# A change to a kernel

A Trainium2 kernel in Tile. Each change is traced through the code before it is run; then its result is given, and at the end why.

## The inputs

From the reference program:

~~~python
D_MODEL = 1024
BATCH = 1
SEQ = 128
DEPTH = 2
DEC_BATCH = 1
DEC_SEQ = 512
PAST_LEN = 256
GRID_W = 64
N_AB = (DEPTH + 1) // 2
N_C = DEPTH // 2
D_FF = 4 * D_MODEL
EPS = 1e-6
ROPE_BASE = 10000.0
Q_BLOCK = 128
H_A = 4
DK_A = D_MODEL // 16
DV_A = D_MODEL // 8
GK_RANK = 16
GATE_NORM = 16.0
GLA_CHUNK = 64
H_B = 8
KV_B = 2
G_B = H_B // KV_B
D_B = 64
WINDOW = 128
WIN_BLOCK = 128
AB_SPLITS = (H_A * DK_A, H_A * DK_A, H_A * DV_A, H_A * DV_A, 2 * GK_RANK, H_B * D_B, KV_B * D_B, KV_B * D_B)
AB_IN = 2 * H_A * DK_A + 2 * H_A * DV_A + 2 * GK_RANK + H_B * D_B + 2 * KV_B * D_B
MIX_AB = H_A * DV_A + H_B * D_B
H_C = 16
NOPE_C = 64
ROPE_C = 32
V_C = 64
Q_LORA = 384
KV_LORA = 256
DOWN_C = Q_LORA + KV_LORA + ROPE_C
kernel_name = 'bidir_hybrid_gla_swa_mla_dit_step'
~~~

The reference program's inputs, by name, type and shape:

~~~text
x_prompt: float32 [1, 128, 1024]
x_sample: float32 [1, 512, 1024]
state_gla_fwd: float32 [1, 1, 4, 64, 128]
state_gla_bwd: float32 [1, 1, 4, 64, 128]
cache_swa_k: float32 [1, 1, 256, 2, 64]
cache_swa_v: float32 [1, 1, 256, 2, 64]
cache_mla_ckv: float32 [1, 1, 256, 256]
cache_mla_kr: float32 [1, 1, 256, 32]
c: float32 [1, 1024]
c_ctx: float32 [1024]
w_mod: float32 [2, 1024, 6144]
b_mod: float32 [2, 6144]
g_norm: float32 [2, 4, 1024]
w_ff1: float32 [2, 1024, 4096]
w_ff2: float32 [2, 4096, 1024]
w_in_ab: float32 [1, 1024, 2336]
w_gk_f: float32 [1, 16, 256]
b_gk_f: float32 [1, 256]
w_gk_b: float32 [1, 16, 256]
b_gk_b: float32 [1, 256]
g_gla: float32 [1, 128]
swa_sink: float32 [1, 8]
w_out_ab: float32 [1, 1024, 1024]
w_mla_down: float32 [1, 1024, 672]
g_mla_q: float32 [1, 384]
g_mla_kv: float32 [1, 256]
w_mla_uq: float32 [1, 384, 1536]
w_mla_ukv: float32 [1, 256, 2048]
w_mla_o: float32 [1, 1024, 1024]
~~~

## The kernel

This version passes the check below. Parts that the changes do not touch are left out, as marked.

~~~python
import math
from contextlib import ExitStack
from itertools import chain
import numpy as np
import concourse.bass as bass
import concourse.tile as tile
from concourse import mybir
from concourse._compat import with_exitstack
F32 = mybir.dt.float32
R = mybir.dt.float32r
U8 = mybir.dt.uint8
BF = mybir.dt.bfloat16
ACTF = mybir.ActivationFunctionType
# ... lines 14 to 16 left out
P = 128
D = 1024
KD = 8
NS = 4
NT = 5
T = 640
DFF = 4096
EPS = 1e-6
HA = 4
HB = 8
HC = 16
CTX = 256
NEG = -1.0e30
LEVELS = (128, 64, 32, 16, 8, 4, 2)
# ... lines 31 to 38 stand in the diff
MODP = 500
PVP = 150
OA = 2
QR = 1
EARLY = ((0, 0),)
EV = (0,)
MLA_PLAN = dict(kc=1.5, uq=0.3, half=0.3, gen=-0.38, ghi=0.18, glo=0.62, glate=0.81, max=0.46, exp=1.08, div=1.11, tr=1.34,
                hi=1.56, lo=2.41, pv=3.11, of=0.29, oadd=0.39, olate=0.41, uw=1.19, small=0.92, last=0.51)
def shape_constants():
# ... lines 48 to 55 left out
    for n, b in enumerate(LEVELS):
        same = (i[:, None] // b) == (i[None, :] // b)
# ... lines 58 to 67 left out
    def angles(nf):
        inv = (np.float32(10000.0) ** (-np.arange(nf, dtype=np.float32) / np.float32(nf))).astype(np.float32)
# ... lines 70 to 78 left out
    for r0 in range(0, P, 16):
        ax = r0 // 16 % 2
        for hf in range(2):
            r = slice(r0 + hf * 8, r0 + hf * 8 + 8)
            tab[r, 0] = cs[:, ax].T
            tab[r, 1] = (sn if hf else -sn)[:, ax].T
# ... lines 85 to 87 left out
def kernel_body(ctx: ExitStack, tc: tile.TileContext, I, O, dbg=None, stop=None):
    nc = tc.nc
    v, s, g, pe, sy = nc.vector, nc.scalar, nc.gpsimd, nc.tensor, nc.sync
    const = ctx.enter_context(tc.tile_pool(name="const", bufs=1))
    ring = ctx.enter_context(tc.tile_pool(name="ring", bufs=12))
    rawp = ctx.enter_context(tc.tile_pool(name="rawp", bufs=3))
    hp = ctx.enter_context(tc.tile_pool(name="hp", bufs=1))
    small = ctx.enter_context(tc.tile_pool(name="small", bufs=8))
    dram = ctx.enter_context(tc.tile_pool(name="dram", bufs=1, space=bass.MemoryType.DRAM))
    Hh = hp.tile([P, KD, T], R, name="Hh")
    Hl = hp.tile([P, KD, T], R, name="Hl")
    ident = const.tile([P, P], F32, name="ident")
    sy.dma_start(out=ident, in_=I["k_ident"])
# ... lines 101 to 103 left out
    gdr = dram.tile([2, 2, 2, D], F32, name="gdr")
    xdr = [dram.tile([NT, P, D], F32, name=f"xdr{i}") for i in range(3)]
# ... lines 106 to 109 left out
    def f32(ap):
        return ap.bitcast(F32)
    def gpair(out, in0, in1, op):
        g.tensor_tensor(out=out, in0=in0, in1=in1, op=op)
    def split(hi, lo, src, sub=v.tensor_tensor):
        s.copy(out=hi, in_=src)
        sub(out=lo, in0=src, in1=f32(hi), op=ALU.subtract)
    def mm3(out, a, b, first, last):
        (ah, al), (bh, bl) = a, b
        pe.matmul(out, lhsT=ah, rhs=bh, start=first, stop=False)
        pe.matmul(out, lhsT=ah, rhs=bl, start=False, stop=False)
        pe.matmul(out, lhsT=al, rhs=bh, start=False, stop=last)
    def wtile(shape, dmas, alloc=None):
        n = int(np.prod(shape[1:]))
        raw = rawp.tile([P, 1024], F32, tag="raw", name="raw")
        hi, lo = (alloc() if alloc else ring.tile([P, 1024], R, tag="w", name="wt") for _ in range(2))
        def view(t):
            ap = t[:, 0:n]
            if len(shape) == 3:
                ap = ap.rearrange("p (a b) -> p a b", b=shape[2])
            return ap
        dmas(view(raw))
        split(hi[:, 0:n], lo[:, 0:n], raw[:, 0:n])
        return view(hi), view(lo)
# ... lines 134 to 148 left out
        sy.dma_start(out=gn[0:64], in_=I["g_norm"].rearrange("l i (k p) -> (l i k) p", p=P))
        sy.dma_start(out=gn[64:80], in_=I["b_mod"][0, 0:2 * D].rearrange("(k p) -> k p", p=P))
        cr = sp.tile([16, P], F32, name="cr")
        sy.dma_start(out=cr[0:8], in_=I["c_ctx"].rearrange("(k p) -> k p", p=P))
        sy.dma_start(out=cr[8:16], in_=I["c"].rearrange("o (k p) -> (o k) p", p=P))
# ... lines 154 to 158 left out
        ps = pp.tile([P, 512], F32, tag="md", name="ps")
# ... lines 160 to 175 left out
    def mod_part(l, parts, ps, bank, mr, gr, halved=False):
# ... lines 177 to 218 left out
    def mod_steps(l, parts, rp, pp, tag, ps):
        halved = len(parts) == 1
        w = I["w_mod"][l]
        for x in range(KD // 2 if halved else KD):
            raw = rp.tile([P, 2, 1024], F32, tag="mraw", name="mraw", bufs=2)
# ... lines 224 to 234 left out
        xn = rawp.tile([P, D], F32, tag="raw", name="xn")
        mod_part(l, parts, ps, lambda name: pp.tile([P, 512], F32, tag=tag, name=name), xn[:, 0:512], xn[:, 512:1024], halved)
    def mod_visits(l, parts, np_, pp):
        def bank(name):
            return pp.tile([P, 512], F32, tag="md", name=name)
        def raws(what):
            out = []
            for tag, (k, p) in zip(("xt", "xn", "hf", "mx"), what):
                raw = np_.tile([P, D], F32, tag=tag, name="mraw", bufs=2)
# ... lines 244 to 246 left out
        ps = bank("psmod")
# ... lines 248 to 259 left out
            xs = np_.tile([P, D], F32, tag="mx", name="mh", bufs=2)
            v.tensor_copy(out=xs[0:64, 0:512], in_=ps[64:128])
            v.tensor_tensor(out=ps[0:64], in0=ps[0:64], in1=xs[0:64, 0:512], op=ALU.add)
        xn = np_.tile([P, D], F32, tag="mx", name="mp", bufs=2)
        mod_part(l, parts, ps, bank, xn[:, 0:512], xn[:, 512:1024])
        yield
    def rstd_of(src, n, np_):
        junk = np_.tile([P, n], BF, tag="junk", name="junk", bufs=1)
# ... lines 268 to 273 left out
    def load_x(i, t, np_, xbufs=2):
        xt = np_.tile([P, D], F32, tag="xt", name="xt", bufs=xbufs)
        sy.dma_start(out=xt, in_=xsrc(i, t))
        return xt
    def pre(l, half, t, xt, np_, pp):
        q = 1 if t < NS else 0
        rs = rstd_of(xt, D, np_)
        xn = np_.tile([P, D], F32, tag="xn", name="xn", bufs=2)
        v.tensor_scalar_mul(xn, xt, rs)
        ps = [pp.tile([P, 4, P], F32, tag="h", name="pst") for _ in range(2)]
        for k in range(KD):
            pe.transpose(ps[k // 4][:, k % 4, :], xn[:, k * P:(k + 1) * P], ident)
        f = np_.tile([P, KD, P], F32, tag="hf", name="hf", bufs=2)
        G, S = gmod[l, half], mod[l]
        for k in range(KD):
            if k >= 4:
                s.activation(out=f[:, k, :], in_=ps[1][:, k - 4, :], func=ACTF.Identity,
                             scale=G[:, k, q:q + 1], bias=S[:, 3 * half, k, q:q + 1])
            else:
                v.tensor_scalar(f[:, k, :], ps[0][:, k, :], G[:, k, q:q + 1], S[:, 3 * half, k, q:q + 1],
                                op0=ALU.mult, op1=ALU.add)
        ts = slice(t * P, (t + 1) * P)
        for a in (0, 4):
            s.copy(out=Hh[:, a:a + 4, ts], in_=f[:, a:a + 4])
        gpair(Hl[:, 0:4, ts], f[:, 0:4], f32(Hh[:, 0:4, ts]), ALU.subtract)
        v.tensor_tensor(out=Hl[:, 4:8, ts], in0=f[:, 4:8], in1=f32(Hh[:, 4:8, ts]), op=ALU.subtract)
    def start(sp, pp):
# ... lines 301 to 307 left out
        def load_mod(c):
            k0, k1 = spans[c]
            n = (k1 - k0) * P
            raw = sp.tile([P, 2, KD, 256], F32, tag="mraw", name="mraw", bufs=3)
# ... lines 312 to 315 left out
        def load_a(k):
# ... lines 317 to 319 left out
            hi, lo = wtile([P, 2, 288], dm)
            return [(hi[:, i, :], lo[:, i, :]) for i in range(2)]
        mraw = [load_mod(0)]
        for t, xt in enumerate(xts):
# ... lines 324 to 326 left out
                ps = pp.tile([P, 512], F32, tag="st", name="pst")
# ... lines 328 to 336 left out
        pa = [pp.tile([P, 512], F32, tag="st", name="pa") for _ in range(NT)]
        pf = [pp.tile([P, 512], F32, tag="st", name="pf") for _ in range(2)]
# ... lines 339 to 367 left out
        for c in range(5):
            if c < 4:
                condition(c + 1)
            for k in range(*spans[c]):
                for t in range(NT):
                    ts = slice(t * P, (t + 1) * P)
# ... lines 374 to 380 left out
    def post(l, w, t, src, gate, i, np_):
        q = 1 if t < NS else 0
        xt = load_x(i, t, np_)
        rs = rstd_of(src, D, np_)
        v.scalar_tensor_tensor(out=src, in0=src, scalar=rs, in1=gate[:, q, :], op0=ALU.mult, op1=ALU.mult)
        (gpair if t < NS else v.tensor_tensor)(out=xt, in0=xt, in1=src, op=ALU.add)
        sy.dma_start(out=xdst(i + 1, t), in_=xt)
        return xt
    def load_gate(l, w, np_):
        gt = np_.tile([P, 2, D], F32, tag="gate", name="gate", bufs=1)
        for q in range(2):
            sy.dma_start(out=gt[:, q, :], in_=gdr[l, w, q].partition_broadcast(P))
        return gt
    def tok_steps(w_tiles, ncol, consume, pp, groups=((0, 1), (2, 3), (4,)), tag="mm"):
        for grp in groups:
            pss = [pp.tile([P, 512], F32, tag=tag, name="pst") for _ in grp]
            for k in range(KD):
                for t, ps in zip(grp, pss):
                    ts = slice(t * P, (t + 1) * P)
                    mm3(ps[:, 0:ncol], (Hh[:, k, ts], Hl[:, k, ts]), w_tiles[k], k == 0, k == KD - 1)
            for t, ps in zip(grp, pss):
                consume(t, ps[:, 0:ncol])
            yield
    def tok_groups(*a, **kw):
        for _ in tok_steps(*a, **kw):
            pass
    def w_tok(w, c0, n, per=2, alloc=None):
        out = []
        for k in range(0, KD, per):
            hi, lo = wtile([P, per, n], lambda r, k=k: sy.dma_start(out=r, in_=rows(w, k, per)[:, :, c0:c0 + n]),
                           alloc)
            out += [(hi[:, i, :], lo[:, i, :]) for i in range(per)]
        return out
    def w_feat(w, c0):
        return wtile([P, KD, P], lambda r: sy.dma_start(out=r, in_=rows(w, 0, KD)[:, :, c0:c0 + P]))
    def feat_mm(wt, consume, pp, parts=(0, 1), TG=TG):
        hi, lo = wt
        for a in parts:
            c0, c1 = TG[a]
            ps = pp.tile([P, 512], F32, tag="mm", name="psf")
            for k in range(KD):
                mm3(ps[:, 0:c1 - c0], (hi[:, k, :], lo[:, k, :]), (Hh[:, k, c0:c1], Hl[:, k, c0:c1]), k == 0, k == KD - 1)
            consume(a, c0, c1, ps[:, 0:c1 - c0])
    def hid_tile(np_):
        return np_.tile([P, 2, T], R, tag="hid", name="hid", bufs=6)
    def out_weights(load, ks, alloc=None):
        wt = {}
        for k in ks:
            for n in range(2):
                hi, lo = wtile([P, 2, 512], lambda r: load(r, k, n), alloc if k == 6 else None)
                for i in range(2):
                    wt[k + i, n] = hi[:, i, :], lo[:, i, :]
        return wt
    def out_ahead(load, pp, acc, ts):
        wt = out_weights(load, (0, 2))
        for t in ts:
            for n in range(2):
                ps = pp.tile([P, 512], F32, tag="mm", name="pso")
                for k in range(4):
                    mm3(ps, (Hh[:, k, t * P:(t + 1) * P], Hl[:, k, t * P:(t + 1) * P]), wt[k, n], k == 0, k == 3)
                s.copy(out=acc[t][:, n * 512:(n + 1) * 512], in_=ps)
        return wt
    def out_proj(l, load, np_, pp, gate, accs, ahead=None):
        def alloc():
            return hid_tile(np_).rearrange("p a b -> p (a b)")
        begun = ()
        if ahead:
            wt, begun = ahead
        else:
            wt = out_weights(load, (0, 2))
        wt.update(out_weights(load, (4, 6), alloc))
        for t in range(NT):
            ts = slice(t * P, (t + 1) * P)
            pss = [pp.tile([P, 512], F32, tag="mm", name="pso") for _ in range(2)]
            k0 = 4 if t in begun else 0
            for k in range(k0, KD):
                for n in range(2):
                    mm3(pss[n], (Hh[:, k, ts], Hl[:, k, ts]), wt[k, n], k == k0, k == KD - 1)
            acc = begun[t] if k0 else accs(t)
            for n in range(2):
                c = slice(n * 512, n * 512 + 512)
                if k0:
                    v.tensor_tensor(out=acc[:, c], in0=pss[n], in1=acc[:, c], op=ALU.add)
                else:
# ... lines 465 to 531 stand in the diff
            v.tensor_tensor(out=lo, in0=x, in1=f32(hi), op=ALU.subtract)
        def squares_of(ps, x, hi, lo):
            s.activation(out=x, in_=ps, func=ACTF.Relu)
# ... lines 535 to 561 stand in the diff
            return raw
        def operand(src):
            o = ring.tile([P, 1024], R, tag="w", name="wo")
# ... lines 565 to 573 stand in the diff
                ps = pp.tile([P, 512], F32, tag=tag, name="psw")[:, 0:n]
                for k in range(hk):
                    mm3(ps, A[k], B[k], k == 0, k == hk - 1)
                return ps
            def add(o, ps, x):
                v.tensor_tensor(out=o, in0=ps, in1=x, op=ALU.add)
            p1 = out(operand(a11), B11, "mm")
            s.copy(out=c12, in_=p1)
            p2 = out(operand(a12), B21, "h")
            add(c11, p2, c12)
            squares(c11, h0[:, 0, t1], h0[:, 1, t1])
            v.tensor_tensor(out=sm, in0=a21, in1=a22, op=ALU.add)
            v.tensor_tensor(out=a21, in0=a11, in1=a21, op=ALU.subtract)
            v.tensor_tensor(out=a11, in0=sm, in1=a11, op=ALU.subtract)
            p6 = out(operand(a11), TS["T2"], "mm")
            add(c12, p6, c12)
            p7 = out(operand(a21), TS["T3"], "h")
            add(c21, p7, c12)
            p5 = out(operand(sm), TS["T1"], "mm")
            add(c22, p5, c21)
            squares(c22, h1[:, 0, t2], h1[:, 1, t2])
            add(c12, p5, c12)
            v.tensor_tensor(out=a12, in0=a12, in1=a11, op=ALU.subtract)
            p3 = out(operand(a12), B22, "h")
            add(c12, p3, c12)
            squares(c12, h0[:, 0, t2], h0[:, 1, t2])
# ... lines 600 to 620 stand in the diff
            if e < last:
                for c in range(2):
                    ns = slice(c * 512, (c + 1) * 512)
                    wt = {}
                    for k in range(0, nf, 2):
# ... lines 626 to 632 stand in the diff
                        if e == 0:
# ... lines 634 to 639 stand in the diff
                for t in range(NT):
                    pss = [pp.tile([P, 512], F32, tag="mm", name="ps2") for _ in range(2)]
                    for k in range(nf):
                        for c in range(2):
                            ns = slice(c * 512, (c + 1) * 512)
                            mm3(pss[c], lhs(k, t), (wts[k][0][:, ns], wts[k][1][:, ns]), k == 0, k == nf - 1)
# ... lines 646 to 652 stand in the diff
        nl = len(LEVELS)
        gmask = ap.tile([P, nl, P], U8, name="gmask")
        diag2 = ap.tile([P, P], F32, name="diag2")
        gmf = rawp.tile([P, nl + 1, P], F32, tag="raw", name="raw")
        sy.dma_start(out=gmf, in_=I["k_gmask"])
        g.tensor_copy(out=gmask, in_=gmf[:, 0:nl])
        g.tensor_copy(out=diag2, in_=gmf[:, nl])
        x0 = f32(ring.tile([P, 1024], R, tag="w", name="x0"))
        x1 = f32(ring.tile([P, 1024], R, tag="w", name="x1"))
        tri = x0[:, 0:256].rearrange("p (d n) -> p d n", d=2)
        sy.dma_start(out=tri, in_=I["k_tri"])
        rope = bp.tile([P, NS, 2, 2, 16], F32, name="rope")
        sy.dma_start(out=rope, in_=I["k_rope_b"])
        wgk = x0[0:33, 256:768]
        g.memset(wgk, 0.0)
        sy.dma_start(out=wgk[0:16, 0:256], in_=I["w_gk_f"][0])
        sy.dma_start(out=wgk[16:32, 256:512], in_=I["w_gk_b"][0])
        sy.dma_start(out=wgk[32:33, 0:256], in_=I["b_gk_f"])
        sy.dma_start(out=wgk[32:33, 256:512], in_=I["b_gk_b"])
# ... lines 672 to 675 left out
        sy.dma_start(out=S_f[0], in_=I["state_gla_fwd"][0, 0].rearrange("(p r) d e -> (r d) p e", r=2))
        sy.dma_start(out=S_b[3], in_=I["state_gla_bwd"][0, 0].rearrange("(p r) d e -> (r d) p e", r=2))
        gcol = ap.tile([P, 1], F32, name="gcol")
        sy.dma_start(out=gcol, in_=I["g_gla"].rearrange("o e -> e o"))
        kr = bp.tile([P, 7, P], F32, name="kr")
        vt = bp.tile([P, 7, P], F32, name="vt")
        sy.dma_start(out=kr[:, 5:7, :], in_=I["cache_swa_k"][0, 0].rearrange("(t p) h d -> p t (h d)", p=P))
        sy.dma_start(out=vt[:, 5:7, :], in_=I["cache_swa_v"][0, 0].rearrange("(t p) h d -> p t (h d)", p=P))
        bT = ap.tile([P, 2, 2, T], F32, name="bT")
        def rope_tok(out, src, t, nh, tmp_pool):
            xv = src.rearrange("p (h a f j) -> p h a f j", h=nh, a=2, f=2)
            ov = out.rearrange("p (h a f j) -> p h a f j", h=nh, a=2, f=2)
            tmp = tmp_pool.tile([P, 2, nh, 2, 16], F32, tag=f"rt{nh}", name="rt", bufs=1)
            def tab(i):
                return rope[:, t, i].unsqueeze(1).to_broadcast([P, nh, 2, 16])
            for f in range(2):
                v.tensor_tensor(out=ov[:, :, :, f, :], in0=xv[:, :, :, f, :], in1=tab(0), op=ALU.mult)
                v.tensor_tensor(out=tmp[:, f], in0=xv[:, :, :, 1 - f, :], in1=tab(1), op=ALU.mult)
            v.tensor_tensor(out=ov[:, :, :, 0, :], in0=ov[:, :, :, 0, :], in1=tmp[:, 0], op=ALU.subtract)
            v.tensor_tensor(out=ov[:, :, :, 1, :], in0=ov[:, :, :, 1, :], in1=tmp[:, 1], op=ALU.add)
        los = {}
        def use_a(t, ps):
# ... lines 698 to 701 left out
            else:
                s.copy(out=kr[:, t, :], in_=ps[:, 0:128])
                sy.dma_start(out=O["new_cache_swa_k"][0, 0].rearrange("s h d -> s (h d)"), in_=kr[:, t, :])
            s.copy(out=vt[:, t, :], in_=ps[:, 128:256])
# ... lines 706 to 708 left out
        def lows(pp):
# ... lines 710 to 712 left out
            for t in range(NT):
                src = pt[32 * t:32 * t + 32, 0:P] if t < NS else pt[0:32, P:2 * P]
                v.tensor_copy(out=loT[0:32, t * P:(t + 1) * P], in_=src)
        def decays(t, pp):
            pz = pp.tile([P, 512], F32, tag="gm", name="psz")
            pe.matmul(pz, lhsT=loT[:, t * P:(t + 1) * P], rhs=wgk, start=True, stop=True)
            x = f32(ring.tile([P, 1024], R, tag="w", name="ld"))
            lds[t], e = x[:, 0:512], x[:, 512:1024]
            s.activation(out=e, in_=pz, func=ACTF.Abs)
            s.activation(out=e, in_=e, func=ACTF.Exp, scale=-1.0)
            s.activation(out=e, in_=e, func=ACTF.Ln, bias=1.0)
            v.scalar_tensor_tensor(out=lds[t], in0=pz, scalar=0.0, in1=e, op0=ALU.min, op1=ALU.subtract)
        def sums(t, pp):
            ts = slice(t * P, (t + 1) * P)
# ... lines 727 to 731 left out
            s.activation(out=bT[:, :, :, ts], in_=pb.rearrange("p (d q n) -> p d q n", d=2, q=2), func=ACTF.Copy, scale=1.0 / 16.0)
# ... lines 733 to 751 left out
        def use_b(a, c0, c1, ps, f=0):
# ... lines 753 to 758 left out
        for (c0, c1), ps in zip(TG, pf):
# ... lines 760 to 773 left out
    def gla_levels(A, p, pp, ap):
        qT, kT, bT, gmask = (A[n] for n in ("qT", "kT", "bT", "gmask"))
        AT = A["AT", p]
        def scores(Q, K, use):
            for n0, n1 in ((0, 4), (4, 5)):
                ps = pp.tile([P, 2, 4, P], F32, tag="w2", name="psA")
                for n in range(n0, n1):
                    for r in range(2):
                        rs, ts = slice(r * 64, r * 64 + 64), slice(n * P, (n + 1) * P)
# ... lines 783 to 789 left out
        for li, B in enumerate(LEVELS):
# ... lines 791 to 797 left out
            rb = bb[:, :, 1, 0:1].to_broadcast([P, nb, h])
# ... lines 799 to 808 left out
    def gla_states(A, p, pp, ap):
# ... lines 810 to 823 left out
        for d in range(2):
            ns = ((0, 1, 2, NS), (3, 2, 1, NS))[d]
# ... lines 826 to 835 left out
            for i, n in enumerate(ns):
                st = ap.tile([P, P], F32, tag="st", name="st", bufs=12) if i < 3 else ap.tile([P, P], F32, tag="stp", name="stp", bufs=2)
# ... lines 838 to 846 left out
    def gla_out(A, p, pp, ap):
# ... lines 848 to 852 left out
        for n0, nn in ((0, NS), (NS, 1)):
            bank = [pp.tile([P, 512], F32, tag="mm", name="pso") for _ in range(2 if nn > 1 else 1)]
# ... lines 855 to 861 left out
            for n in range(n0, min(n0 + nn, NS)):
                ts = slice(n * P, (n + 1) * P)
# ... lines 864 to 923 left out
        for _, _, fn, a in sorted(plan, key=lambda x: x[:2]):
            fn(*a)
    def swa_keys(A, pp, ap):
        kr = A["kr"]
        raw = rawp.tile([P, 1024], F32, tag="raw", name="raw")
        bandf = raw[:, 0:256].rearrange("p (a n) -> p a n", a=2)
        sy.dma_start(out=bandf, in_=I["k_band"])
# ... lines 931 to 935 left out
        sy.dma_start(out=sink, in_=I["swa_sink"][0].partition_broadcast(P))
        kh = [ring.tile([P, 1024], R, tag="w", name="kh")[:, 0:7 * P] for _ in range(2)]
        kl = [ring.tile([P, 1024], R, tag="w", name="kl")[:, 0:7 * P] for _ in range(2)]
        ps = pp.tile([P, KD, P], F32, tag="w2", name="psk")
# ... lines 940 to 948 left out
    def swa(A, pp, sp, ap, side):
# ... lines 950 to 960 left out
        bank = pp.tile([P, 512], F32, tag="mm", name="psov")
        qs, Ps, PTs, Ss, outs = {}, {}, {}, {}, {}
        def queries(t):
            ps = pp.tile([P, 8, P], F32, tag="w2", name="psq")[:, 0:4]
# ... lines 965 to 973 left out
        def scores(t, h):
# ... lines 975 to 977 left out
            ps = pp.tile([P, 1024], F32, tag="w2", name="pss")
            s.copy(out=ps[:, n:n + 1], in_=sink[:, h:h + 1])
            for o, k0, w in segs:
# ... lines 981 to 983 left out
                for i, (mo, mi) in enumerate(ms):
                    pe.matmul(ps[:, mo:mo + P], lhsT=idr, rhs=band[:, mi], start=False, stop=i == len(ms) - 1)
            Ss[t, h] = ps, n
        def soft_max(t, h):
            ps, n = Ss[t, h]
            st = small.tile([P, 2], F32, tag="sm", name="sm")
            v.tensor_reduce(out=st[:, 0:1], in_=ps[:, 0:n + 1], axis=AX.X, op=ALU.max, negate=True)
            Ss[t, h] = ps, n, st
        def soft_exp(t, h):
            ps, n, st = Ss[t, h]
            if h % 4 == 0:
                if (t, h // 4) in EARLY:
                    Ps[t, h // 4] = [f32(ring.tile([P, 1024], R, tag="w", name="Pr")) for _ in range(4)]
# ... lines 997 to 999 left out
            s.activation(out=Ps[t, h // 4][h % 4][:, 0:n + 1], in_=ps[:, 0:n + 1], func=ACTF.Exp, bias=st[:, 0:1], accum_out=st[:, 1:2])
        def soft_div(t, h):
            _, n, st = Ss.pop((t, h))
            p = Ps[t, h // 4][h % 4][:, 0:n]
            v.reciprocal(st[:, 1:2], st[:, 1:2])
            g.tensor_scalar(p, p, st[:, 1:2], 1.0, op0=ALU.mult, op1=ALU.mult)
        def trans(t, kv, b):
            if (t, kv) not in PTs and (t, kv) in EARLY:
                r = [f32(ring.tile([P, 1024], R, tag="w", name="PTr")) for _ in range(2)]
                PTs[t, kv] = [r[i // 2][:, i % 2 * 512:i % 2 * 512 + 512] for i in range(4)]
            elif (t, kv) not in PTs:
# ... lines 1011 to 1016 left out
            (s.copy if b % 2 else v.tensor_copy)(out=PTs[t, kv][b], in_=pt)
        def values(t):
            vidx = list(enumerate(tile_plan(t)[1]))[::-1]
            outs[t] = bank
            with tc.high_priority(offset=PVP):
                for i, (b, vi) in enumerate(vidx):
# ... lines 1023 to 1025 left out
        def store(t):
            ts = slice(t * P, (t + 1) * P)
            split(Hh[:, 4:8, ts], Hl[:, 4:8, ts], outs[t].rearrange("p (j n) -> p j n", j=4))
        plan, W, clock = [], SWA_PLAN, 0.0
        def at(time, fn, *a):
            plan.append((time, len(plan), fn, a))
        for t in range(NT):
# ... lines 1033 to 1049 left out
            at(max(done, clock + w * W["out"]), store, t)
        for i in range(20):
            at(W["mod"] + i * W["side"], next, side, None)
        for _, _, fn, a in sorted(plan, key=lambda x: x[:2]):
            fn(*a)
    def load_w_out(r, k, n):
        w = I["w_out_ab"][0]
        if k < 4:
            sy.dma_start(out=r, in_=rows(w, k, 2)[:, :, n * 512:(n + 1) * 512])
        else:
            for q in range(2):
                r0 = 512 + q * 256 + (k - 4) * 64
                sy.dma_start(out=r[q * 64:q * 64 + 64],
                             in_=w[r0:r0 + 128, n * 512:(n + 1) * 512].rearrange("(k p) n -> p k n", p=64))
# ... lines 1064 to 1070 stand in the diff
        ps = pp.tile([P, 512], F32, tag="mm", name="psg")
        pe.transpose(ps[:, 0:5], gq, ident[0:5, 0:5])
        v.tensor_scalar_mul(gqT[:, 0:3], ps[:, 0:3], 2.0)
        v.tensor_scalar_mul(gqT[:, 3:5], ps[:, 3:5], 16.0)
        gk = mp.tile([P, 256], F32, name="gk")
        sy.dma_start(out=gk, in_=I["g_mla_kv"][0].partition_broadcast(P))
        cc = mp.tile([P, 2, 288], F32, name="cc")
        sy.dma_start(out=cc[:, :, 0:256], in_=I["cache_mla_ckv"][0, 0].rearrange("(t p) n -> p t n", p=P))
        sy.dma_start(out=cc[:, :, 256:288], in_=I["cache_mla_kr"][0, 0].rearrange("(t p) n -> p t n", p=P))
        return rope_k, gqT, gk, cc
    def mla_down(cq, ck, Kb, pp, mp, wp, consts, early):
        rope_k, gqT, gk, cc = consts
        w = I["w_mla_down"][0]
        def keys(j, src, scaled, kro):
            ks = slice(j * P, (j + 1) * P)
# ... lines 1086 to 1089 left out
            f = mp.tile([P, 3, P], F32, tag="cf", name="cf", bufs=2)
# ... lines 1091 to 1095 left out
            split(ck[:, 0, :, ks], ck[:, 1, :, ks], f[:, 0:2])
            for i in range(2):
                s.copy(out=Kb[i][64:96, 0, ks], in_=pt[0:32, 256:384])
                v.tensor_tensor(out=Kb[i][64:96, 1, ks], in0=pt[0:32, 256:384], in1=f32(Kb[i][64:96, 0, ks]), op=ALU.subtract)
        for j in range(2):
            keys(j, cc[:, j, 0:256], False, cc[:, j, 256:288])
        w1 = w_tok(w, 0, 512)
        w2 = w_tok(w, 512, 160, per=4, alloc=lambda: wp.tile([P, 640], R, tag="wd", name="wd", bufs=4))
        items = early(pp, "mm", mp)
# ... lines 1105 to 1109 left out
        for t in range(NT):
            ts = slice(t * P, (t + 1) * P)
            pa = pp.tile([P, 512], F32, tag="mm", name="psa")
            pb = pp.tile([P, 512], F32, tag="mm", name="psb")
            for k in range(KD):
                a = (Hh[:, k, ts], Hl[:, k, ts])
                mm3(pa, a, w1[k], k == 0, k == KD - 1)
                mm3(pb[:, 0:160], a, w2[k], k == 0, k == KD - 1)
            c = mp.tile([P, 672], F32, tag="c", name="c", bufs=2)
            s.copy(out=c[:, 0:512], in_=pa)
            v.tensor_copy(out=c[:, 512:672], in_=pb[:, 0:160])
            rq = rstd_of(c[:, 0:384], 384, mp)
            rk = rstd_of(c[:, 384:640], 256, mp)
# ... lines 1123 to 1127 left out
            f = mp.tile([P, 3, P], F32, tag="cf", name="cf", bufs=2)
            for k in range(3):
                v.tensor_scalar_mul(f[:, k, :], pt[:, k * P:(k + 1) * P], gqT[:, k:k + 1])
            split(cq[:, 0, :, ts], cq[:, 1, :, ts], f)
            kro = c[:, 640:672]
            if t < NS:
                kt = mp.tile([P, 3, 32], F32, tag="krt", name="krt", bufs=2)
                xv = kro.rearrange("p (a f j) -> p a f j", a=2, f=2)
                ov = kt[:, 0].rearrange("p (a f j) -> p a f j", a=2, f=2)
                for f_ in range(2):
                    v.tensor_tensor(out=ov[:, :, f_], in0=xv[:, :, f_], in1=rope_k[:, t, 0], op=ALU.mult)
                    v.tensor_tensor(out=kt[:, 1 + f_, 0:16].rearrange("p (a j) -> p a j", a=2), in0=xv[:, :, 1 - f_],
                                    in1=rope_k[:, t, 1], op=ALU.mult)
                for f_, op in ((0, ALU.subtract), (1, ALU.add)):
                    v.tensor_tensor(out=ov[:, :, f_], in0=ov[:, :, f_], in1=kt[:, 1 + f_, 0:16].rearrange("p (a j) -> p a j", a=2), op=op)
                kro = kt[:, 0]
            else:
                co = mp.tile([P, 3, P], F32, tag="cf", name="co", bufs=2).rearrange("p a b -> p (a b)")[:, 0:256]
                v.scalar_tensor_tensor(out=co, in0=c[:, 384:640], scalar=16.0, in1=gk, op0=ALU.mult, op1=ALU.mult)
# ... lines 1147 to 1151 left out
    def mla_attn(cq, ck, Kb, qp):
        w_uq, w_ukv = I["w_mla_uq"][0], I["w_mla_ukv"][0]
        uq, ukv, Vt, Vr, Q, raws, bank, tabs = {}, {}, {}, {}, {}, {}, {}, {}
        pp = mp = None
# ... lines 1156 to 1159 left out
        def load_uq(h4):
            for x in range(2):
                raw = rawp.tile([P, 1024], F32, tag="raw", name="raw")
# ... lines 1163 to 1165 left out
        def split_uq(h4, rp=None):
            hi = ring.tile([P, 1024], R, tag="w", name="wh")
            lo = ring.tile([P, 1024], R, tag="w", name="wl")
# ... lines 1169 to 1178 left out
        def load_ukv(h4):
            raw = rawp.tile([P, 1024], F32, tag="raw", name="raw")
            sy.dma_start(out=raw.rearrange("p (k n) -> p k n", k=2), in_=rows(w_ukv, 0, 2)[:, :, h4 * P:(h4 + 4) * P])
            raws[h4, "kv"] = raw
        def split_ukv(h4):
            raw = raws.pop((h4, "kv"))
# ... lines 1185 to 1206 left out
        def gen_k(h0, i):
            c0, c1 = ((0, 512), (512, 896))[i]
# ... lines 1209 to 1216 left out
            def lo():
# ... lines 1218 to 1222 left out
        def gen_q(h, i):
            c0, c1, n = 320 * i, 320 * i + 320, 320
# ... lines 1225 to 1235 left out
            def lo():
# ... lines 1237 to 1248 left out
        def gen_r(h4, i, tab=None):
            c0, c1, n = 320 * i, 320 * i + 320, 320
# ... lines 1251 to 1255 left out
            _, ur = uq[h4]
# ... lines 1257 to 1272 left out
        def scores(h, t):
            k0, n = (0, 768) if t < NS else (768, P)
            ts = slice(t * P, (t + 1) * P)
            ps = pp.tile([P, 1024], F32, tag="S", name="psS")
            for x in range(1 if t < NS else 2):
                q, K = Q[h + x], Kb[(h + x) % 4]
                for c0 in range(0, n, 512):
                    c1 = min(n, c0 + 512)
# ... lines 1281 to 1283 left out
        def soft_max(h, t):
            ps = st_[h, t]
            st = small.tile([P, 2, 2], F32, tag="sm", name="sm")
# ... lines 1287 to 1293 left out
        def soft_exp(h, t):
            ps, st = st_[h, t]
# ... lines 1296 to 1299 left out
        def soft_div(h, t):
            Pm, st = st_[h, t]
# ... lines 1302 to 1357 left out
        def rest(psum, pool):
            nonlocal pp, mp
            pp, mp = psum, pool
# ... lines 1361 to 1378 left out
            for i in range(2):
                for x in range(2):
                    for c in range(2):
                        cs = slice(c * 448, c * 448 + 448)
                        at(W["kc"] + i + 0.25 * (2 * x + c), lambda i=i, x=x, cs=cs: g.tensor_scalar(
                            Kb[2 + i][64:96, x, cs], f32(Kb[i][64:96, x, cs]), 1.0, 1.0, op0=ALU.mult, op1=ALU.mult))
            for h in range(0, HC, 2):
# ... lines 1386 to 1392 left out
                for u, (hd, t) in enumerate(units):
# ... lines 1394 to 1411 left out
                    clock += 1.0 if t < NS else W["last"]
            for _, _, fn in sorted(plan, key=lambda x: x[:2]):
# ... lines 1414 to 1418 left out
                self.cm = tc.tile_pool(name="ps", bufs=1, space=PSUM, reuse_waits="tile")
# ... lines 1420 to 1424 left out
            def tile(self, shape, dt, tag, name):
                return self.p.tile(shape, dt, tag=tag, name=name, bufs=bufs[tag])
        return PP()
    def sb(name, side="left"):
        return tc.tile_pool(name=name, bufs=1, side=side, reuse_waits="tile")
    es = ctx.enter_context(ExitStack())
    ds, as_ = (ctx.enter_context(ExitStack()) for _ in range(2))
    ms, gs = ExitStack(), ExitStack()
    with pools(st=7, md=1) as ps:
# ... lines 1434 to 1438 left out
    with ms, pools(mm=2, gm=2, w2=2) as ps:
# ... lines 1440 to 1443 left out
        def acc_tile(np_, t):
            early = t < OA
            return (acp if early else np_).tile([P, D], F32, tag="acc", name="acc", bufs=OA if early else NT - OA)
        with sb("wa") as wa, sb("wp") as wp:
            pm = ps.tile([P, 512], F32, tag="mm", name="psmod")
            swa(MIX, ps, wa, wp, chain(*(mod_steps(0, parts, wp, ps, "gm", pm) for parts in ((2, 3), (4,)))))
            if stop == "swa":
                return
            begun = {t: acc_tile(None, t) for t in range(OA)}
            ahead = out_ahead(load_w_out, ps, begun, range(OA)), begun
    with pools(mm=4, h=3, md=1) as ps:
        consts = mla_consts(dk, ps)
        with sb("fp") as fp:
            accs = lambda t: acc_tile(fp, t)
            out_proj(0, load_w_out, fp, ps, load_gate(0, 0, fp), accs, ahead)
# ... lines 1459 to 1465 stand in the diff
            if stop == "ff0":
                return
        as_.close()
        mp = es.enter_context(sb("mp"))
        cq = mp.tile([P, 2, 3, T], R, name="cq")
        ck = mp.tile([P, 2, 2, 7 * P], R, name="ck")
        Kb = [mp.tile([96, 2, 7 * P], R, name=f"Kb{i}") for i in range(2)]
        early, rest = mla_attn(cq, ck, Kb, mp)
# ... lines 1474 to 1480 left out
        with sb("tp") as tp:
            rest(ps, tp)
    dump(o3h=f32(Hh), o3l=f32(Hl))
    if stop == "mla":
        return
    es.close()
    with pools(mm=4, h=3, md=1) as ps:
        with sb("fq") as fp:
            accs = lambda t: fp.tile([P, D], F32, tag="acc", name="acc", bufs=NT)
# ... lines 1490 to 1496 stand in the diff
        "w_mla_ukv", "w_mla_o"]
_OUTS = [("y_prompt", (1, 128, 1024)), ("y_sample", (1, 512, 1024)), ("new_state_gla_fwd", (1, 1, 4, 64, 128)),
         ("new_state_gla_bwd", (1, 1, 4, 64, 128)), ("new_cache_swa_k", (1, 1, 128, 2, 64)),
         ("new_cache_swa_v", (1, 1, 128, 2, 64)), ("new_cache_mla_ckv", (1, 1, 128, 256)),
         ("new_cache_mla_kr", (1, 1, 128, 32))]
def kernel(**inputs):
    import concourse.bacc as bacc
    from concourse.bass_utils import run_bass_kernel_spmd
    nc = bacc.Bacc("TRN2", target_bir_lowering=False, num_devices=1)
    arrays, I, O = {}, {}, {}
# ... lines 1507 to 1510 left out
        I[name] = nc.dram_tensor(f"in_{name}", a.shape, F32, kind="ExternalInput").ap()
# ... lines 1512 to 1516 left out
    return tuple(r.results[0][f"out_{name}"] for name, _ in _OUTS)
~~~

## The check

Each version is built for the chip and then run in the instruction-level simulator with its race detector on. The run must end, and the outputs must be finite and agree with the reference within bounds. A version can fail by a data race, a semaphore race, a deadlock, NaN or inf, wrong values, a read of memory that it has not written, or a refusal by the build. The simulator fills memory that was never written with NaN and refuses most reads of bytes that still belong to an earlier tile. Tile gives a tile its slot at its first write; tiles of one tag take their slots in the order in which the code first writes them, while other ready work may be reordered; a deadlock over slots is found when the kernel is built.

## Change 1, to the kernel above

~~~diff
--- before.py
+++ after.py
@@ -31,8 +31,10 @@
 TG = ((0, 384), (384, 640))
 GLA_PLAN = dict(lead=11.695, dec=-2.1, ddec=2.2, keys=14.702, lev=10.0, levp=30.0,
                 dlev=3.6, sta=46.82, stap=8.47, dsta=2.78, out=89.6, outp=10.27)
-FF_CUTS = (6, 4, 4, 4, 4, 4, 6)
-PAIR_CUTS = (6, 4, 4, 4, 4, 6, 4)
+FF_CUTS = (6, 4, 4, 4, 4, 6, 4)
+FF_PAIRS = (3, 1)
+RB = (5, 6)
+VISITS = {0: ((), (1, 4, 6, 9)), 1: ((0, 2, 3), (2, 5, 8)), 2: ((0, 1, 2), (0,))}
 SWA_PLAN = dict(q=-1.814, max=2.03, exp=-2.022, div=1.647, tr=1.096, trb=0.72,
                 pv=9.323, out=4.445, small=1.2, mod=15.72, side=0.84)
 PTB = 6
@@ -465,67 +467,14 @@
                     (v.tensor_copy if n else s.copy)(out=acc[:, c], in_=pss[n])
             xt = post(l, 0, t, acc, gate, 2 * l, np_)
             pre(l, 1, t, xt, np_, pp)
-    def ff(l, np_, pp, gate, hpool, accs, side=iter(())):
-        w1, w2 = I["w_ff1"][l], I["w_ff2"][l]
-        acc = [accs(t) for t in range(NT)]
-        def relu2(ht):
-            def consume(a, c0, c1, ps):
-                n = c1 - c0
-                r = hpool.tile([P, 384], F32, tag="r", name="r", bufs=3)
-                s.activation(out=r[:, 0:n], in_=ps, func=ACTF.Relu)
-                s.activation(out=ht[:, 0, c0:c1], in_=r[:, 0:n], func=ACTF.Square)
-                v.tensor_tensor(out=r[:, 0:n], in0=r[:, 0:n], in1=r[:, 0:n], op=ALU.mult)
-                v.tensor_tensor(out=ht[:, 1, c0:c1], in0=r[:, 0:n], in1=f32(ht[:, 0, c0:c1]), op=ALU.subtract)
-            return consume
-        f0, last = 0, len(FF_CUTS) - 1
-        for e, nf in enumerate(FF_CUTS):
-            if e == last:
-                gt = gate()
-            hid = []
-            if e == 0:
-                wts = [w_feat(w1, f * P) for f in range(nf)]
-                hid = [hid_tile(hpool) for _ in range(nf)]
-                for a in range(2):
-                    for f in range(nf):
-                        feat_mm(wts[f], relu2(hid[f]), pp, parts=(a,), TG=((0, 256), (256, 640)))
-            else:
-                for f in range(nf):
-                    wt = w_feat(w1, (f0 + f) * P)
-                    ht = hid_tile(hpool)
-                    feat_mm(wt, relu2(ht), pp)
-                    hid.append(ht)
-                    if e < last and f % 2:
-                        next(side, None)
-            wts = [wtile([P, D], lambda r, k=k: sy.dma_start(out=r, in_=w2[(f0 + k) * P:(f0 + k + 1) * P]))
-                   for k in range(nf)]
-            for t in range(NT):
-                ts = slice(t * P, (t + 1) * P)
-                pss = [pp.tile([P, 512], F32, tag="mm", name="ps2") for _ in range(2)]
-                for k in range(nf):
-                    for n in range(2):
-                        ns = slice(n * 512, (n + 1) * 512)
-                        mm3(pss[n], (hid[k][:, 0, ts], hid[k][:, 1, ts]), (wts[k][0][:, ns], wts[k][1][:, ns]), k == 0, k == nf - 1)
-                for n in range(2):
-                    ns = slice(n * 512, (n + 1) * 512)
-                    if e == 0:
-                        s.copy(out=acc[t][:, ns], in_=pss[n])
-                    else:
-                        v.tensor_tensor(out=acc[t][:, ns], in0=pss[n], in1=acc[t][:, ns], op=ALU.add)
-                if 0 < e < last and t == 2:
-                    next(side, None)
-                if e == last:
-                    xt = post(l, 1, t, acc[t], gt, 2 * l + 1, np_)
-                    if l == 0:
-                        pre(1, 0, t, xt, np_, pp)
-            f0 += nf
-    def ff_pairs(l, np_, pp, gate, accs):
+    def ff(l, np_, pp, gate, accs, side=iter(())):
         w1, w2 = I["w_ff1"][l], I["w_ff2"][l]
         acc = [accs(t) for t in range(NT)]
         n, hk = T // 2, KD // 2
         B11, B12, B21, B22 = ([(Hh[:, a + k, c:c + n], Hl[:, a + k, c:c + n]) for k in range(hk)]
                               for a, c in ((0, 0), (0, n), (hk, 0), (hk, n)))
         def tmp():
-            return np_.tile([P, 384], F32, tag="r", name="r", bufs=6)[:, 0:n]
+            return np_.tile([P, 384], F32, tag="r", name="r", bufs=RB[l])[:, 0:n]
         def squares(x, hi, lo):
             v.scalar_tensor_tensor(out=x, in0=x, scalar=0.0, in1=x, op0=ALU.max, op1=ALU.mult)
             s.copy(out=hi, in_=x)
@@ -535,27 +484,30 @@
             s.activation(out=hi, in_=x, func=ACTF.Square)
             v.tensor_tensor(out=x, in0=x, in1=x, op=ALU.mult)
             v.tensor_tensor(out=lo, in0=x, in1=f32(hi), op=ALU.subtract)
+        def whole(h, lo):
+            x = tmp()
+            v.tensor_tensor(out=x, in0=f32(h), in1=f32(lo), op=ALU.add)
+            return x
         def token_sums():
-            g2 = np_.tile([P, 2, D], R, tag="gate", name="tg", bufs=1)
-            store = [g2[:, 0], g2[:, 1]] + [np_.tile([P, D], R, tag=x, name="ts", bufs=2) for x in ("xt", "xt", "xn", "xn", "hf", "hf")]
-            rows_ = [st[:, i * n:i * n + n] for st in store for i in range(3)]
+            store = [np_.tile([P, 2, D], R, tag="gate", name="tg", bufs=1).rearrange("p a b -> p (a b)")]
+            store += [np_.tile([P, D], R, tag=x, name="ts", bufs=2) for x in ("xt", "xn", "hf") * 2]
+            rows_ = [st[:, i * n:i * n + n] for j, st in enumerate(store) for i in range(3 if j else 6)]
             out = {"T1": B12}
             for i, name in enumerate(("T2", "T3", "T4")):
                 out[name] = [(rows_[8 * i + 2 * k], rows_[8 * i + 2 * k + 1]) for k in range(hk)]
             for k in range(hk):
-                q = []
-                for B in (B11, B12, B22, B21):
-                    x = tmp()
-                    v.tensor_tensor(out=x, in0=f32(B[k][0]), in1=f32(B[k][1]), op=ALU.add)
-                    q.append(x)
-                b11, b12, b22, b21 = q
+                b11, b12, b22 = (whole(*B[k]) for B in (B11, B12, B22))
                 v.tensor_tensor(out=b11, in0=b12, in1=b11, op=ALU.subtract)
                 v.tensor_tensor(out=b12, in0=b22, in1=b12, op=ALU.subtract)
                 v.tensor_tensor(out=b22, in0=b22, in1=b11, op=ALU.subtract)
-                v.tensor_tensor(out=b21, in0=b21, in1=b22, op=ALU.subtract)
-                for x, name in ((b11, "T1"), (b22, "T2"), (b12, "T3"), (b21, "T4")):
+                for x, name in ((b22, "T2"), (b12, "T3"), (b11, "T1")):
                     split(*out[name][k], x)
             return out
+        def last_sum(TS):
+            for k in range(hk):
+                b21, s2 = whole(*B21[k]), whole(*TS["T2"][k])
+                v.tensor_tensor(out=b21, in0=b21, in1=s2, op=ALU.subtract)
+                split(*TS["T4"][k], b21)
         def load_w1(f, pool, tag, **kw):
             raw = pool.tile([P, D], F32, tag=tag, name="raw", **kw)
             sy.dma_start(out=raw.rearrange("p (k n) -> p k n", k=KD), in_=rows(w1, 0, KD)[:, :, f * P:(f + 1) * P])
@@ -565,9 +517,9 @@
             split(o[:, 0:512], o[:, 512:1024], src)
             return [(o[:, k * P:(k + 1) * P], o[:, 512 + k * P:512 + (k + 1) * P]) for k in range(hk)]
         def pair(f, h0, h1, TS):
-            ra, rb = load_w1(f, rawp, "raw"), load_w1(f + 1, np_, "sraw", bufs=2)
+            ra, rb = load_w1(f, rawp, "raw"), load_w1(f + 1, np_, "mx", bufs=2)
             a11, a12, a21, a22 = ra[:, 0:512], ra[:, 512:1024], rb[:, 0:512], rb[:, 512:1024]
-            sm = np_.tile([P, 512], F32, tag="s1", name="s1", bufs=1)
+            sm = np_.tile([P, 512], F32, tag="junk", name="s1", bufs=1)
             t1, t2 = slice(0, n), slice(n, T)
             c12, c11, c21, c22 = (tmp() for _ in range(4))
             def out(A, B, tag):
@@ -600,21 +552,29 @@
             p4 = out(operand(a22), TS["T4"], "mm")
             add(c21, p4, c21)
             squares(c21, h1[:, 0, t1], h1[:, 1, t1])
-        f0, last = 0, len(PAIR_CUTS) - 1
+        f0, last = 0, len(FF_CUTS) - 1
         TS = None
-        for e, nf in enumerate(PAIR_CUTS):
+        for e, nf in enumerate(FF_CUTS):
             hid = [hid_tile(np_) for _ in range(nf)]
+            after = VISITS.get(e, ((), ())) if l == 0 else ((), ())
+            def use(ht):
+                return lambda a, c0, c1, ps: squares_of(ps, np_.tile([P, 384], F32, tag="r", name="r", bufs=RB[l])[:, 0:c1 - c0],
+                                                        ht[:, 0, c0:c1], ht[:, 1, c0:c1])
             if e == 0:
                 wts = [w_feat(w1, f * P) for f in range(nf)]
                 for a in range(2):
                     for f in range(nf):
-                        def use(a, c0, c1, ps, ht=hid[f]):
-                            squares_of(ps, np_.tile([P, 384], F32, tag="r", name="r", bufs=6)[:, 0:c1 - c0], ht[:, 0, c0:c1], ht[:, 1, c0:c1])
-                        feat_mm(wts[f], use, pp, parts=(a,), TG=((0, 256), (256, 640)))
-                TS = token_sums()
+                        feat_mm(wts[f], use(hid[f]), pp, parts=(a,), TG=((0, 256), (256, 640)))
+            elif e < FF_PAIRS[l]:
+                for f in range(nf):
+                    feat_mm(w_feat(w1, (f0 + f) * P), use(hid[f]), pp)
+                    if f in after[0]:
+                        next(side, None)
             else:
                 for f in range(0, nf, 2):
                     pair(f0 + f, hid[f], hid[f + 1], TS)
+            if e == FF_PAIRS[l] - 1 and not after[1]:
+                TS = token_sums()
             def lhs(k, t):
                 ts = slice(t * P, (t + 1) * P)
                 return hid[k][:, 0, ts], hid[k][:, 1, ts]
@@ -626,7 +586,7 @@
                         hi, lo = wtile([P, 2, 512], lambda r: sy.dma_start(out=r, in_=rows(w2, f0 + k, 2)[:, :, ns]))
                         for i in range(2):
                             wt[k + i] = hi[:, i, :], lo[:, i, :]
-                    for t in range(NT) if e == 0 else (3, 4, 2, 0, 1):
+                    for i, t in enumerate(range(NT) if e < FF_PAIRS[l] else (3, 4, 2, 0, 1)):
                         ps = pp.tile([P, 512], F32, tag="mm", name="ps2")
                         for k in range(nf):
                             mm3(ps, lhs(k, t), wt[k], k == 0, k == nf - 1)
@@ -634,6 +594,12 @@
                             s.copy(out=acc[t][:, ns], in_=ps)
                         else:
                             v.tensor_tensor(out=acc[t][:, ns], in0=ps, in1=acc[t][:, ns], op=ALU.add)
+                        if 5 * c + i in after[1]:
+                            next(side, None)
+                            if e == FF_PAIRS[l] - 1 and 5 * c + i == after[1][-1]:
+                                TS = token_sums()
+                if e == FF_PAIRS[l] - 1:
+                    last_sum(TS)
             else:
                 wts = [wtile([P, D], lambda r, k=k: sy.dma_start(out=r, in_=w2[(f0 + k) * P:(f0 + k + 1) * P])) for k in range(nf)]
                 gt = gate()
@@ -646,7 +612,9 @@
                     for c in range(2):
                         ns = slice(c * 512, (c + 1) * 512)
                         v.tensor_tensor(out=acc[t][:, ns], in0=pss[c], in1=acc[t][:, ns], op=ALU.add)
-                    post(l, 1, t, acc[t], gt, 2 * l + 1, np_)
+                    xt = post(l, 1, t, acc[t], gt, 2 * l + 1, np_)
+                    if l == 0:
+                        pre(1, 0, t, xt, np_, pp)
             f0 += nf
     def mixer_ab(ap, bp, pa, pf, wf):
         w_in = I["w_in_ab"][0]
@@ -1064,7 +1032,7 @@
     def mla_consts(mp, pp):
         rope_k = mp.tile([P, NS, 2, 2, 8], F32, name="rope_k")
         sy.dma_start(out=rope_k, in_=I["k_rope_k"])
-        gq = mp.tile([5, P], F32, name="gq")
+        gq = rawp.tile([P, 1024], F32, tag="raw", name="raw")[0:5, 0:P]
         sy.dma_start(out=gq[0:3], in_=I["g_mla_q"][0].rearrange("(k p) -> k p", p=P))
         sy.dma_start(out=gq[3:5], in_=I["g_mla_kv"][0].rearrange("(k p) -> k p", p=P))
         gqT = mp.tile([P, 5], F32, name="gqT")
@@ -1459,7 +1427,7 @@
             dump(h1h=f32(Hh), h1l=f32(Hl))
             if stop == "out0":
                 return
-            ff(0, fp, ps, lambda: load_gate(0, 1, fp), fp, accs,
+            ff(0, fp, ps, lambda: load_gate(0, 1, fp), accs,
                chain(*(mod_visits(l, parts, fp, ps)
                        for l, parts in ((0, (5,)), (1, (0, 1)), (1, (2, 3)), (1, (4, 5))))))
             dump(h2h=f32(Hh), h2l=f32(Hl))
@@ -1490,7 +1458,7 @@
             out_proj(1, lambda r, k, n: sy.dma_start(out=r, in_=rows(I["w_mla_o"][0], k, 2)[:, :, n * 512:(n + 1) * 512]),
                      fp, ps, load_gate(1, 0, fp), accs)
             dump(h3h=f32(Hh), h3l=f32(Hl))
-            ff_pairs(1, fp, ps, lambda: load_gate(1, 1, fp), accs)
+            ff(1, fp, ps, lambda: load_gate(1, 1, fp), accs)
 _INS = ["x_prompt", "x_sample", "state_gla_fwd", "state_gla_bwd", "cache_swa_k", "cache_swa_v", "cache_mla_ckv",
         "cache_mla_kr", "c", "c_ctx", "w_mod", "b_mod", "g_norm", "w_ff1", "w_ff2", "w_in_ab", "w_gk_f", "b_gk_f",
         "w_gk_b", "b_gk_b", "g_gla", "swa_sink", "w_out_ab", "w_mla_down", "g_mla_q", "g_mla_kv", "w_mla_uq",
~~~

### Trace

1. Hunks in order.
   - Constants: `FF_CUTS` becomes (6,4,4,4,4,6,4); `FF_PAIRS`, `RB` and `VISITS` are new.
   - The old `ff` goes, and `ff_pairs` becomes `ff`, with tag "r" at `RB[l]` buffers and a `side` argument.
   - `whole` is new. `token_sums` stores in gate/xt/xn/hf, and T4 moves to `last_sum`.
   - `pair`: "sraw" becomes "mx", "s1" becomes "junk".
   - Main loop: direct cuts for `e < FF_PAIRS[l]`, side visits, and the calls of `token_sums` and `last_sum`.
   - Last cut: `pre(1, 0, ...)` for l = 0.
   - `mla_consts`: `gq` is taken from `rawp`.
   - Both call sites.

2. Cuts. 6+4+4+4+4+6+4 = 32, and 32·128 = 4096 = DFF. Each cut is even, so `for f in range(0, nf, 2)` and `for k in range(0, nf, 2)` cover it. The largest is 6, equal to the "hid" bufs. At e = 1, four new hid tiles reuse slots as the second product of e = 0 finishes, and that product needs nothing from e = 1. The last cut, nf = 4, takes 8 of 12 ring slots.

3. Are the store rows large enough? `store[0]` is 2·1024 = 2048 wide and gives 6 rows of 320, ending at 1920. The six others give 3 rows each, ending at 960 of 1024. Total 6+18 = 24; the last index is 8·2+2·3+1 = 23. `("xt","xn","hf") * 2` is consumed in that order at bufs=2, so each tag fills both its slots and asks for no third.

4. Sums. For k = 0, `b11, b12, b22 = whole(...)` are full values. Then b11 = B12−B11, b12 = B22−B12, b22 = B22−b11. The old code split b22 as T2, b12 as T3 and b11 as T1; the new list does the same. T1 is `B12` itself, so `split` overwrites Hh and Hl at k 0..3, columns 320..639. B12[k] was read by `whole` first, and B12[k+1] is other bytes. T4 was b21−b22; `last_sum` forms B21 minus `whole(*TS["T2"][k])`. T2 is intact, and B21 lies at k 4..7, columns 0..319, which T1 does not touch. The hi+lo round trip changes only the last bits.

5. Does anything still need the original B12? For l = 0 the direct cuts e = 0, 1, 2 read Hh in `feat_mm`, all issued in code before the second product of e = 2. `token_sums` runs there at `5 * c + i == 0`. From e = 3, `pair` uses B11, B21, B22 and TS. The write after read is tracked on Hh and Hl.

6. Is TS built exactly once per layer? l = 0: e = 2 has `after[1] == (0,)`, so `not after[1]` is false, and the inner branch fires at c = 0, i = 0, where `after[1][-1]` is 0. l = 1: `after` is `((), ())` and FF_PAIRS is 1, so it fires at e = 0 before the second product. At e = 0 and 1 of l = 0 the comparison with `FF_PAIRS[l] - 1 == 2` fails. `last_sum` follows both c loops at e = 2 or e = 0, before any `pair`.

7. T4 rows 16 and 17 share xt#2 with row 15 (T3, k = 3), which is written in `token_sums`. xn#2 and hf#2 get their first write in `last_sum`. Could another xt, xn or hf tile come between and starve? Only `mod_visits` could, and `VISITS` has no trip after the one at e = 2. The inner call of `next` stands before `token_sums`.

8. Does `side` run out? Trips: e = 0 has 4; e = 1 has 3+3 = 6; e = 2 has 3+1 = 4; total 14. The old loop had 5 cuts × (2+1) = 15, with a `None` default. Raws are one [P, D] for each (k, part), four per trip: 8/4 = 2 for `(5,)` and 16/4 = 4 for each pair of parts, so 2+4+4+4 = 14 if the visit yields once a set. Lines 248 to 259, which hold the yield of the loop, are left out. The printed lines show no shortage, and 15 could have carried one spare.

9. Do the visits finish before their readers? Gate part 5 of layer 0 is read by `gt = gate()` in the last cut, and mod[1] by `pre(1, 0, ...)`; both come after e = 2 in code. The "md" bank is separate from "mm" and "h", so an open mod accumulation crossing other matmuls shares no bank with them.

10. Deadlock on "r" with 5 slots? `pair` has c12, c11, c21, c22 live: 4. `token_sums` holds 3 at a time, `last_sum` 2, `use` 1. First writes go c12, c11, c21, c22. The next pair's c12 takes the fifth, and its c11 waits for the old c11, which `squares(c11, ...)` frees early. No cycle.

11. Tag "mx": [P, D] F32, bufs=2, the same as in `mod_visits`. `rb` is read until `operand(a22)`, then freed. "junk": [P,512] F32 is 2048 bytes and [P,1024] BF is 2048 bytes, bufs=1. `sm` is dead after `operand(sm)`, before `rstd_of` in `post`.

12. Gate tag at l = 0: T2 and part of T3 live there until the last pair. `gt = gate()` comes after the last cut's pairs, so the slot frees without needing gt. `post` loads xt likewise, after T3 and T4 are read.

13. `use(hid[f])` binds ht as an argument, so no late-binding error. The widest slice is 384, equal to the r tile. `squares_of` on ScalarE reads PSUM and writes SBUF, which is legal. `i` from the `wt[k + i]` loop is rebound by `enumerate` before use.

14. `gq` in raw: DMA writes rows 0..2 and 3..4, columns 0..127; the transpose reads exactly [5,128]. The raw slot frees after it.

15. Space at l = 0: "r" grows by 2·1536 = 3072 bytes, and gq's 512 leave `dk`. Visible sum: Hh and Hl 40960, ring 49152, rawp 12288; fp has xt, xn, hf, mx and gate 40960, hid 30720, r 7680, junk 2048, acc 12288; early acc 8192. Total 204288. ident 512 and the constants of `mla_consts` (512+20+1024+2304) bring it to 208660. The Trainium skill's SBUF page gives about 208 KiB usable, which leaves about 4,200 for mod, gmod, small and the unprinted consts. The full total cannot be formed. At l = 1, sraw 8192 and s1 2048 go and mx 8192 comes: less than before.

16. `pre` at the last cut writes Hh for token tile t. All readers of Hh in this layer are pairs issued earlier, and the second product reads hid only.

17. Weighing: no certain fault found. The riskiest new access is the overwrite of B12 in the middle of e = 2, closed by every `feat_mm` preceding it and by `pair` using only B11, B21 and B22. What remains is the unprinted yield count (wrong or unwritten modulation) and a tight space sum (refusal). The forecast is that it passes.

Verdict before the run: it passes the check (chance of passing: 80 in 100).

### Result

The version passed the check.

## Why change 1 passed

A near version deadlocked:

~~~text
DeadlockException: Deadlock detected!
Tile raw_5865 (needed by I-5868, InstDMACopy from kernel.py::586) is waiting for a slot of tag 'raw' (without tag= or offset=, a tile's tag is its name) of pool 'rawp' (bufs=3); all of that tag's slots are held by raw_5569, raw_5714, raw_5859.
Tile mp_5431 (needed by I-5432, InstDMACopy from kernel.py::183) is waiting for a slot of tag 'mx' of pool 'fp' (bufs=2); all of that tag's slots are held by mraw_5349, mraw_5421.
Tile mraw_5417 (needed by I-5418, InstDMACopy from kernel.py::246) is waiting for a slot of tag 'xn' of pool 'fp' (bufs=2); all of that tag's slots are held by mraw_5345, ts_5252.
[cut]
~~~

From that version to this one:

~~~diff
--- before.py
+++ after.py
@@ -35,5 +35,5 @@
 FF_PAIRS = (3, 1)
 RB = (5, 6)
-VISITS = {0: ((), (1, 4, 6, 9)), 1: ((0, 2, 3), (2, 5, 8)), 2: ((0, 2), (0, 4))}
+VISITS = {0: ((), (1, 4, 6, 9)), 1: ((0, 2, 3), (2, 5, 8)), 2: ((0, 1, 2), (0,))}
 SWA_PLAN = dict(q=-1.814, max=2.03, exp=-2.022, div=1.647, tr=1.096, trb=0.72,
                 pv=9.323, out=4.445, small=1.2, mod=15.72, side=0.84)
@@ -574,5 +574,5 @@
                 for f in range(0, nf, 2):
                     pair(f0 + f, hid[f], hid[f + 1], TS)
-            if e == FF_PAIRS[l] - 1:
+            if e == FF_PAIRS[l] - 1 and not after[1]:
                 TS = token_sums()
             def lhs(k, t):
@@ -597,4 +597,6 @@
                         if 5 * c + i in after[1]:
                             next(side, None)
+                            if e == FF_PAIRS[l] - 1 and 5 * c + i == after[1][-1]:
+                                TS = token_sums()
                 if e == FF_PAIRS[l] - 1:
                     last_sum(TS)
~~~

The easiest place to break is the sharing of "xt", "xn" and "hf" (bufs=2) between `token_sums` and the last `mod_visits` trips. `token_sums` writes T3 rows into the first tile of each tag, and `pair` reads them up to the last cut.

The near version built TS before the second product of cut 2 and kept trips at positions 0 and 4 inside it. Its message shows `mraw_5417` waiting for "xn", held by `mraw_5345` and `ts_5252`. The second is a sums tile that the later pairs still need. `mp_5431`, waiting for "mx", belongs to the same visits, and `raw_5865` is a load that likely queues behind them. The rest of the cycle is cut, so how `mraw_5345` is held is only likely.

This version has the same 14 trips (4+6+4 against 4+6+2+2), but the last one is at position 0. `5 * c + i == after[1][-1]` then calls `token_sums` after that `next(side, None)`, and `not after[1]` stops the early call. The second "xn" and "hf" tiles wait for `last_sum`.

The rule comes from the check and the message: a tag's tiles take slots in the code's order of first writes, so where long-lived sums tiles fill all slots of a tag, the visit tiles of that tag must precede them here.

On a chip. No chip run of this version is shown, and a pass in the simulator leaves that open.

The trace in hindsight. The forecast was right. Step 7 decided it: no visit follows `token_sums`, and `next` stands before it. Step 17 ranked the B12 overwrite as riskiest, while the near version broke on these slots.

Step 12 is false: "T2 and part of T3 live there". The gate tile has rows 0 to 5, which is T2 for k = 0 to 2 only; T2's last pair and T3 start in the first "xt" tile. Step 16 is false: "All readers of Hh in this layer are pairs issued earlier". Cuts 0 to 2 of layer 0 read it through `feat_mm`, also earlier.

The result settles the open space total of step 15 and shows the modulation values within bounds. Steps 8, 9 and 15 rested on left-out lines.

To carry over. When long-lived tiles fill all slots of the tags of a helper interleaved through a generator, check that the helper's last tile of each tag is first written before them, and that nothing asks for that tag until they are released.
